# A change to a kernel

A Trainium2 kernel in raw Bass. Each change is traced through the code before it is run; then its result is given, and at the end why.

## The inputs

From the reference program:

~~~python
D_MODEL = 1024
BATCH = 1
SEQ = 2048
DEPTH = 1
CHUNK = 64
GM_BLOCK = 128
GM_HEADS = 4
GM_HEAD_DIM = 128
GM_DIM = GM_HEADS * GM_HEAD_DIM
HG_HEADS = 4
HG_DK = 128
HG_DV = 128
HG_FDIM = HG_HEADS * HG_DK
HG_IDIM = HG_HEADS * HG_DV
N_BRANCH = 2
D_FF = 2816
CONV_W = 3
EPS = 1e-6
TINY = 1e-30
LB_MAX = 0.999
IN_SIZES = (GM_DIM, GM_DIM, HG_FDIM, HG_FDIM, HG_IDIM, HG_IDIM, N_BRANCH * D_MODEL)
IN_COLS = 2 * GM_DIM + 2 * HG_FDIM + 2 * HG_IDIM + N_BRANCH * D_MODEL
kernel_name = "hybrid_gmlp_hgrn2_convffn_trunk"
_drawn_inputs = setup_inputs
def setup_inputs(seed: int = 0) -> dict:
    key = jax.random.key(seed)
    ks = jax.random.split(key, 20)
    f32 = jnp.float32
    def nrm(k, shape, scale):
        return jax.random.normal(k, shape, f32) * scale
    return {
        "x": nrm(ks[0], (BATCH, SEQ, D_MODEL), 1.0),
        "mix_norm": 1.0 + nrm(ks[1], (DEPTH, D_MODEL), 0.05),
        "w_in": nrm(ks[2], (DEPTH, D_MODEL, IN_COLS), D_MODEL ** -0.5),
        "gm_ln_g": 1.0 + nrm(ks[3], (DEPTH, GM_DIM), 0.05),
        "gm_ln_b": nrm(ks[4], (DEPTH, GM_DIM), 0.02),
        "gm_ws": nrm(ks[5], (DEPTH, GM_HEADS, GM_BLOCK, GM_BLOCK), GM_BLOCK ** -0.5),
        "gm_bs": 1.0 + nrm(ks[6], (DEPTH, GM_HEADS, GM_BLOCK), 0.1),
        "hg_lb_logits": nrm(ks[7], (DEPTH, HG_FDIM), 0.5),
        "hg_norm_g": 1.0 + nrm(ks[8], (DEPTH, HG_DV), 0.05),
        "w_br_gm": nrm(ks[9], (DEPTH, GM_DIM, D_MODEL), GM_DIM ** -0.5),
        "w_br_hg": nrm(ks[10], (DEPTH, HG_IDIM, D_MODEL), HG_IDIM ** -0.5),
        "w_out": nrm(ks[11], (DEPTH, D_MODEL, D_MODEL), D_MODEL ** -0.5),
        "ffn_norm": 1.0 + nrm(ks[12], (DEPTH, D_MODEL), 0.05),
        "w_up": nrm(ks[13], (DEPTH, D_MODEL, 2 * D_FF), D_MODEL ** -0.5),
        "conv_w": nrm(ks[14], (DEPTH, CONV_W, 2 * D_FF), CONV_W ** -0.5),
        "conv_b": nrm(ks[15], (DEPTH, 2 * D_FF), 0.02),
        "w_down": nrm(ks[16], (DEPTH, D_FF, D_MODEL), D_FF ** -0.5),
        "final_norm": 1.0 + nrm(ks[17], (D_MODEL,), 0.05),
    }
def setup_inputs(seed=0):
    import zlib
    import numpy as np
    out = dict(_drawn_inputs(seed))
    spreads = {}
    factors = {'gm_ln_g': 4.112,
     'gm_ln_b': 8.0,
     'hg_norm_g': 3.474,
     'conv_b': 4.232,
     'gm_bs': 2.955,
     'ffn_norm': 2.711}
    for name, (base, spread) in spreads.items():
        noise = np.random.default_rng([zlib.crc32(name.encode()), seed]).standard_normal(out[name].shape)
        drawn = base * np.exp(spread * noise) if base else spread * noise
        out[name] = __import__('jax').numpy.asarray(drawn.astype(out[name].dtype))
    for name, factor in factors.items():
        out[name] = (out[name] * factor).astype(out[name].dtype)
    return out
~~~

## The kernel

This version passes the check below. Parts that the changes do not touch are left out, as marked.

~~~python
import concourse.bass as bass
from concourse import mybir
F32 = mybir.dt.float32
F32R = mybir.dt.float32r
U32 = mybir.dt.uint32
ACT = mybir.ActivationFunctionType
ALU = mybir.AluOpType
P = 128
D = 1024
SEQ = 2048
TT = 512
NT = SEQ // TT
NC = TT // P
KD = D // P
NH = 4
FF = 2816
KF = FF // P
# ... lines 18 to 24 left out
U_HEAD = U_TOK + KD
# ... lines 26 to 32 left out
B_TOK = 1
B_HEAD = B_TOK + 1
# ... lines 35 to 37 left out
B_DOWN = B_UP + KF
B_TILE = B_DOWN + KD // 2 - B_TOK
# ... lines 40 to 43 left out
C_CW = C_HGN + 1
C_CB = C_CW + 3 * 2 * KF
N_PAR = C_CB + 2 * KF
class Steps:
    def __init__(self, sem, names, head_start=0):
        self.sem, self.names, self.n, self.head_start = sem, names, 0, head_start
    def did(self, name):
        assert self.names[self.n % len(self.names)] == name, (self.names[self.n % len(self.names)], name)
        self.n += 1
        return self.sem, 1
    def at(self, name, turn):
        return self.sem, turn * len(self.names) + (self.names.index(name) + 1 + self.head_start)
    def before(self, turn):
        return self.sem, turn * len(self.names) + self.head_start
def by_parity(ap):
    v = ap.rearrange("p (n a q) -> p n a q", a=2, q=P)
    return v[:, :, 0, :], v[:, :, 1, ::-1]
def parities(ap):
    v = ap.rearrange("p (a n q) -> p a n q", a=2, q=P)
    return v[:, 0, :, :], v[:, 1, :, :]
# ... lines 64 to 78 left out
def build(nc, x_t, w_units, par, masks_in, ident_in, gm_wt, ln_b, gm_bs, out):
# ... lines 80 to 90 left out
        at = top[0]
        top[0] += size
        return at
    BLK = TT * 4
# ... lines 95 to 112 left out
    lower = place("lower", [P, 4, NH])
# ... lines 114 to 118 left out
    scratch = place("scratch", [P, 8])
# ... lines 120 to 131 left out
    a_hi = place("a_hi", [P, NH, TT], F32R, arena)
    a_lo = place("a_lo", [P, NH, TT], F32R, arena + 4 * BLK)
    b_hi = place("b_hi", [P, NH, TT], F32R, arena + 8 * BLK)
    b_lo = place("b_lo", [P, NH, TT], F32R, arena + 12 * BLK)
# ... lines 136 to 139 left out
    qk, kp = place("qk", [P, TT], F32, y_at + BLK), place("kp", [P, TT], F32, y_at + 2 * BLK)
    qk_hi, qk_lo = (place(n, [P, TT], F32R, y_at + (13 + 2 * i) * BLK // 2) for i, n in enumerate(("qk_hi", "qk_lo")))
# ... lines 142 to 146 left out
    total = {}
    for s in LEVELS + [P]:
        total[s] = place(f"total{s}", [P, TT // s], F32, t_at)
# ... lines 150 to 158 left out
    og_act = place("og_act", [P, TT], F32, late)
    head_o = place("head_o", [P, TT], F32, late + BLK)
    rms_first = place("rms_first", [P, TT], F32, late + BLK)
    k_tok = place("k_tok", [P, TT], F32, late + 2 * BLK)
    scores = place("scores", [P, TT], F32, late + 3 * BLK)
# ... lines 164 to 168 left out
    sig_f, sig_nf, sig_q, sig_og = (temp(n, i) for i, n in enumerate(("sig_f", "sig_nf", "sig_q", "sig_og")))
    sq_hi, sq_lo = temp("sq_hi", 0, dt=F32R), temp("sq_lo", 2, dt=F32R)
    gm_mix, v_head = temp("gm_mix", 4), temp("v_head", 5)
    i_tok = place("i_tok", [P, NC, NH * P], F32, pool + 6 * SLOT)
    i_head = place("i_head", [P, TT])
# ... lines 174 to 188 left out
    bank = [nc.alloc_psum_tensor(f"bank{i}", [P, TT], F32) for i in range(8)]
    def sem(name):
        return nc.alloc_semaphore(name)
# ... lines 192 to 196 left out
    half_unit_in, half_hi_made = sem("half_unit_in"), sem("half_hi_made")
    back_made, sums_back = sem("back_made"), sem("sums_back")
    hx_hi_made, hx_lo_made, rms_spread = sem("hx_hi_made"), sem("hx_lo_made"), sem("rms_spread")
    raw_in = [sem("raw_in0"), sem("raw_in1")]
    hi_out = [sem("hi_out0"), sem("hi_out1")]
    lo_out = [sem("lo_out0"), sem("lo_out1")]
    both_in = [sem("both_in0"), sem("both_in1"), sem("both_in2")]
    hi_made, lo_made, unit_done = sem("hi_made"), sem("lo_made"), sem("unit_done")
# ... lines 205 to 220 stand in the diff
    out_act = Steps(sem("out_act"), ["sq0", "hi0", "sq1", "hi1"])
    out_dve = Steps(sem("out_dve"), [f"{n}{j}" for j in range(2) for n in ("f", "sum", "lo")], 1)
    ffn_pe, ffn_act = Steps(sem("ffn_pe"), ["spread"]), Steps(sem("ffn_act"), ["sum_hi", "rms"])
    ffn_dve = Steps(sem("ffn_dve"), ["sum_lo", "inv"])
    res_act = Steps(sem("res_act"), ["sq"])
    res_dve = Steps(sem("res_dve"), ["sum"], 1)
    zero_dve = Steps(sem("zero_dve"), ["scores", "sum_out", "sum_down", "sum_n"])
    first_ssq, first_diag, last_ssq, last_diag = sem("first_ssq"), sem("first_diag"), sem("last_ssq"), sem("last_diag")
    next_act, next_dve = Steps(sem("next_act"), ["sum_hi"]), Steps(sem("next_dve"), ["sum_lo"])
    norm_pe = Steps(sem("norm_pe"), ["spread"])
    norm_act = Steps(sem("norm_act"), ["rms"] + [f"hi{c}" for c in range(KD)])
    pre_act = Steps(sem("pre_act"), ["sq"])
    pre_dve = Steps(sem("pre_dve"), ["sum"], 1)
    names = ["inv", "f0"]
    for c in range(KD):
        names += ([f"f{c + 1}"] if c + 1 < KD else []) + [f"lo{c}"]
    norm_dve = Steps(sem("norm_dve"), names)
    up_tap, up_act = Steps(sem("up_tap"), ["c0", "c1"]), Steps(sem("up_act"), ["silu", "g_hi"])
    up_z = Steps(sem("up_z"), ["in0", "keep0", "in1", "keep1"])
    up_dve = Steps(sem("up_dve"), ["d0", "e0", "d1", "e1", "g", "g_lo"])
    half_done, last_add, last_sq = sem("half_done"), sem("last_add"), sem("last_sq")
    last_rms, last_inv, last_spread, last_out = sem("last_rms"), sem("last_inv"), sem("last_spread"), sem("last_out")
    HT = TT // 2
    tokens_of = [slice(n * HT, (n + 1) * HT) for n in range(2)]
    done_act, done_dve = Steps(sem("done_act"), ["sum_hi"]), Steps(sem("done_dve"), ["sum_lo"])
    fin_pe, fin_act = Steps(sem("fin_pe"), ["spread"]), Steps(sem("fin_act"), ["rms"])
    fin_dve = Steps(sem("fin_dve"), ["inv"] + [f"o{c}" for c in range(KD)], 1)
# ... lines 248 to 250 left out
    def par_dyn(c, i):
        return params[:, bass.ds(c + i, 1)]
    mask_of, at = {0: masks[:, 0:TT]}, TT
# ... lines 254 to 276 left out
    def _(sp):
        def load_raw(u):
            src = w_units[(u + KD // 2) % KD if u < U_HEAD else u]
            if u == 0:
                sp.dma_start(raw[0][:, 0:NC, :], src[:, 0:NC, :]).then_inc(half_unit_in, 16)
                sp.dma_start(raw[0][:, NC:KD, :], src[:, NC:KD, :]).then_inc(raw_in[0], 16)
# ... lines 283 to 380 left out
    def _(act):
# ... lines 382 to 396 left out
        def norm_rms(turn):
            if turn == 0:
                act.wait_ge(first_ssq, 1)
                act.activation(tok_n[:, 0, :], bank[5][:, 0:NC + 2], ACT.Sqrt, bias=eps[:, 0:1],
                               scale=1.0 / D).then_inc(*norm_act.did("rms"))
                return
            act.wait_ge(*norm_pe.at("spread", turn))
            act.activation(rms_next[:, :], bank[7][:, :], ACT.Sqrt, bias=eps[:, 0:1],
                           scale=1.0 / D).then_inc(*norm_act.did("rms"))
# ... lines 406 to 410 left out
        act.activation(lower[:, 1, :], lower[:, 0, :], ACT.Exp).then_inc(pro_act, 1)
        for j in range(2):
            act.sem_inc(evac[j], 1)
        def first_hi(c):
            act.wait_ge(x_first_in[c], 16)
            act.activation(hx_hi[:, c, :], x_in[:, c, :], ACT.Copy, scale=par_col(C_MIXN + c)).then_inc(hx_hi_made, 1)
        def first_weights(j):
            act.wait_ge(raw_in[j], 16)
            act.activation(w_hi[j], raw[j][:, :, :], ACT.Copy).then_inc(hi_made, 1)
        first_hi(0)
        act.wait_ge(half_unit_in, 16)
        act.activation(w_hi[0][:, 0:NC, :], raw[0][:, 0:NC, :], ACT.Copy).then_inc(half_hi_made, 1)
        act.wait_ge(raw_in[0], 16)
        act.activation(w_hi[0][:, NC:KD, :], raw[0][:, NC:KD, :], ACT.Copy).then_inc(hi_made, 1)
# ... lines 425 to 434 left out
        def final_rms(turn):
            act.wait_ge(*fin_pe.at("spread", turn))
            act.activation(rms_done[:, :], bank[5][:, :], ACT.Sqrt, bias=eps[:, 0:1],
                           scale=1.0 / D).then_inc(*fin_act.did("rms"))
        for t in range(0, NT):
            if t:
                act.wait_ge(*res_dve.before(t * KD))
                act.activation(r_hi[:, :], sum_r[:, :], ACT.Copy).then_inc(*done_act.did("sum_hi"))
            for u in range(4):
# ... lines 444 to 446 left out
                if t == 0:
# ... lines 448 to 457 left out
                    if u == 3:
                        act.wait_ge(*norm_pe.at("spread", 0))
                        act.activation(rms_first[:, :], bank[7][:, :], ACT.Copy).then_inc(rms_spread, 1)
                        act.wait_ge(*norm_dve.at("inv", 0))
            def by_rms(c):
                return tok_n[:, 1, c:c + 1] if t == 0 else 1.0
            for c in range(NC):
                freed = (evac[V_BANKS[c]], 1) if c >= 2 else tok_act.did(f"v{c}")
                act.activation(v_tok[:, c, :], bank[V_BANKS[c]][:, :], ACT.Gelu, scale=by_rms(c)).then_inc(*freed)
            for u in range(4, 8):
                if t == 0:
                    norm_hi(0, 2 * (u - 4), 2 * (u - 4) + 2)
                unit_behind(t, U_TOK + u)
            for c in range(NC):
                act.activation(i_tok[:, c, :], bank[4 + c][:, :], ACT.Copy,
                               scale=by_rms((0, 2, NC, NC + 1)[c])).then_inc(*tok_act.did(f"i{c}"))
# ... lines 474 to 479 stand in the diff
                act.wait_ge(*tok_act.at(f"i{NC - 1}", t))
                act.activation(blocks(i_head[:, :], P), i_tok[:, :, bass.ts(h, P)],
                               ACT.Copy).then_inc(*head_act.did("i_head"))
# ... lines 483 to 488 stand in the diff
                act.activation(qk_hi[:, :], qk[:, :], ACT.Copy).then_inc(*head_act.did("qk_hi"))
                unit_behind(t, U_HEAD + 2, u)
                if h == 0 and t:
                    act.wait_ge(out_sent, t * 16 * KD)
                act.activation(gate_a_head[:, h, :], bank[0][:, :], ACT.Sigmoid).then_inc(evac[0], 1)
                unit_behind(t, U_HEAD + 3, u)
                act.activation(sig_og[:, :], bank[1][:, :], ACT.Sigmoid).then_inc(*head_act.did("sig_og"))
# ... lines 496 to 502 stand in the diff
                act.activation(head_o[:, :], bank[4][:, :], ACT.Square).then_inc(*head_act.did("o_sq"))
                act.wait_ge(*head_act.at("o_sq", it))
                act.activation(sq_hi[:, :], head_o[:, :], ACT.Copy).then_inc(*head_act.did("sq_hi"))
# ... lines 506 to 511 stand in the diff
                unit_behind(t, U_MIX + 4 * p + 1)
                act.activation(gate_b[NH + p], bank[1][:, :], ACT.Sigmoid).then_inc(evac[1], 1)
                for j in range(2):
                    unit_behind(t, U_MIX + 4 * p + 2 + j)
            for p in range(0, KD // 2):
                it = t * (KD // 2) + p
                for j in range(2):
                    unit_behind(t, U_OUT + j, p * 2)
                    act.wait_ge(evac[j], t * B_TILE + p + (B_OUT + 1))
# ... lines 521 to 527 left out
                    act.activation(h_hi[:, p * 2 + j, :], h_f32[j][:, :], ACT.Copy).then_inc(*out_act.did(f"hi{j}"))
            act.wait_ge(*out_dve.before((t + 1) * (KD // 2)))
            act.activation(r_hi[:, :], sum_r[:, :], ACT.Copy).then_inc(*ffn_act.did("sum_hi"))
            unit_behind(t, U_UP)
            act.wait_ge(*ffn_pe.at("spread", t))
            act.activation(rms_inv[:, :], bank[5][:, :], ACT.Sqrt, bias=eps[:, 0:1],
                           scale=1.0 / D).then_inc(*ffn_act.did("rms"))
            def last_tap(f, j):
                act.wait_ge(evac[j], t * B_TILE + f + (B_UP + 1))
                if j == 0 and f:
                    act.wait_ge(*up_act.at("silu", t * KF + f - 1))
                act.activation(conv[j][:, :], z[j][:, 2:TT + 2], ACT.Identity, bias=par_col(C_CB + f + j * KF),
                               scale=par_col(C_CW + 4 * KF + f + j * KF)).then_inc(*up_tap.did(f"c{j}"))
# ... lines 541 to 543 left out
            def g_upper(f):
                act.wait_ge(*up_dve.at("g", t * KF + f))
                act.activation(g_hi[:, f, :], g_f32[:, :], ACT.Copy).then_inc(*up_act.did("g_hi"))
# ... lines 547 to 557 left out
            for p in range(KD // 2):
                for j in range(2):
                    if (t, p, j) == (NT - 1, KD // 2 - 1, 1):
                        continue
                    for part in range(3):
                        unit_behind(t, U_DOWN + 6 * p + 3 * j + part)
                        if t + 1 == NT:
                            continue
# ... lines 566 to 568 left out
                        if p == 1 and j == 1 and part == 2:
                            act.wait_ge(*pre_dve.before((t + 1) * KD + KD))
                            act.activation(n_hi[:, :], sum_n[:, :], ACT.Copy).then_inc(*next_act.did("sum_hi"))
# ... lines 572 to 580 left out
        for n in range(2):
# ... lines 582 to 584 left out
            act.activation(tok_r[:, 0, 2 * n:2 * n + 2], bank[4 + n][:, 0:2], ACT.Sqrt, bias=eps[:, 0:1],
                           scale=1.0 / D).then_inc(last_rms, 1)
    @block.vector
    def _(dve):
# ... lines 589 to 641 left out
        def first_lo(c):
            dve.wait_ge(hx_hi_made, c + 1)
            dve.scalar_tensor_tensor(out=hx_lo[:, c, :], in0=x_in[:, c, :], scalar=par_col(C_MIXN + c),
                                     in1=hx_hi[:, c, :].bitcast(F32), op0=ALU.mult,
                                     op1=ALU.subtract).then_inc(hx_lo_made, 1)
        def backwards(hi, lo):
            for dst, src in ((back_hi, hi), (back_lo, lo)):
                v = src[:, :, :].bitcast(F32).rearrange("p k (n a q) -> p k n a q", a=2, q=P)
                dve.tensor_copy(dst[:, :, :, :], v[:, :, :, 1, ::-1]).then_inc(back_made, 1)
# ... lines 651 to 656 left out
        dve.tensor_copy(blocks(sum_r[:, 0:TT // 2], P), by_parity(sum_n[:, :])[1]).then_inc(sums_back, 1)
# ... lines 658 to 663 left out
        def final_out(turn):
            dve.wait_ge(*done_act.at("sum_hi", turn))
            dve.tensor_tensor(r_lo[:, :], sum_r[:, :], r_hi[:, :].bitcast(F32), ALU.subtract).then_inc(*done_dve.did("sum_lo"))
# ... lines 667 to 669 left out
            dve.reciprocal(rms_done[:, :], rms_done[:, :]).then_inc(*fin_dve.did("inv"))
            dve.wait_ge(*fin_dve.at("inv", turn))
            for c in range(KD):
                dve.scalar_tensor_tensor(out=res[:, c, :], in0=res[:, c, :], scalar=par_col(C_FINN + c),
                                         in1=rms_done[:, :], op0=ALU.mult,
                                         op1=ALU.mult).then_inc(*fin_dve.did(f"o{c}"))
        for t in range(0, NT):
            dve.memset(scores[:, :], 0.0).then_inc(*zero_dve.did("scores"))
            if t:
                final_out(t - 1)
            for c in range(NC):
                if c < 2:
                    dve.wait_ge(*tok_act.at(f"v{c}", t))
                else:
                    dve.wait_ge(evac[V_BANKS[c]], t * B_TILE + B_HEAD)
                dve.bn_stats(out=stats[:, c, :], in_=v_tok[:, c, :]).then_inc(*ln_dve.did(f"bn{c}"))
            if t == 0:
                dve.wait_ge(consts_in, N_CONST)
                dve.wait_ge(pro_pe, 1)
                dve.tensor_tensor(gm_b[:, :, :], blocks(bank[3][:, :], P), blocks(bs_row[:, :], P),
                                  ALU.add).then_inc(pro_dve, 1)
# ... lines 691 to 693 left out
            dve.memset(scratch[:, 0:1], 0.0)
            for c in range(NC):
                dve.bn_aggr(out=moments[:, c, :], in_=stats[:, c, :]).then_inc(*ln_dve.did(f"ag{c}"))
            dve.wait_ge(*ln_act.at("std", t))
            dve.reciprocal(spreads[:, 1, :], spreads[:, 0, :]).then_inc(*ln_dve.did("inv"))
            def weights_lo(u):
                if t:
                    return
                dve.wait_ge(lo_made, u)
                dve.wait_ge(hi_made, u + 1)
# ... lines 704 to 709 stand in the diff
                next_lo = U_HEAD + 6 * h + 2
# ... lines 711 to 725 stand in the diff
                for n, (sig, q) in enumerate(zip(by_parity(sig_q[:, :]), by_parity(bank[1][:, :]))):
                    op = dve.tensor_tensor(parities(q0[:, :])[n], sig, q, ALU.mult)
# ... lines 728 to 733 stand in the diff
                def queries(s):
# ... lines 735 to 740 stand in the diff
                    if s == 16:
                        weights_lo(next_lo + 2)
                    t_l, t_r = (half_of(total[s][:, :], 1, n)[:, :, :, 0] for n in (False, True))
                    if s == 16:
                        dve.wait_ge(*head_act.at("qk_hi", it))
                        dve.tensor_tensor(qk_lo[:, :], qk[:, :], qk_hi[:, :].bitcast(F32),
                                          ALU.subtract).then_inc(*head_dve.did("qk_lo"))
                    k_l = interleaved(k_first[s][:, :], s)
                    dve.tensor_copy(k_l, half_of(kp[:, :], s, False)).then_inc(*head_dve.did(f"kc{s}"))
                    then(f"kc{s}")
                    dve.tensor_tensor(half_of(kp[:, :], s, False), k_l, spread(t_r, s),
                                      ALU.mult).then_inc(*head_dve.did(f"kl{2 * s}"))
                    dve.tensor_tensor(total[2 * s][:, :].rearrange("p (a n) -> p a n", a=2), t_l, t_r,
                                      ALU.mult).then_inc(*head_dve.did(f"t{2 * s}"))
                for s in LEVELS:
                    q_r = half_of(qp[:, :], s, True)
                    t_l = half_of(total[s][:, :], 1, False)[:, :, :, 0]
                    if s > 1:
                        then(f"qp{s}")
                        dve.tensor_copy(queries(s), q_r).then_inc(*head_dve.did(f"qr{s}"))
                    if s == 16:
                        dve.wait_ge(*head_act.at("sig_og", it))
                        dve.tensor_tensor(og_act[:, :], sig_og[:, :], bank[1][:, :], ALU.mult).then_inc(evac[1], 1)
                        weights_lo(next_lo + 3)
                    then(f"qr{s}")
                    dve.tensor_tensor(q_r, queries(s), spread(t_l, s), ALU.mult).then_inc(*head_dve.did(f"qp{2 * s}"))
                dve.wait_ge(*ln_dve.at("inv", t))
                for c in range(NC):
                    dve.tensor_scalar(v_head[:, c * P:(c + 1) * P], v_tok[:, c, bass.ts(h, P)], moments[:, c, 0:1],
                                      spreads[:, 1, c:c + 1], ALU.subtract, ALU.mult).then_inc(*head_dve.did(f"vh{c}"))
                for n, (s, made, before) in enumerate(((1, "s1", f"vh{NC - 1}"), (0, "s1", "m1"), (2, "s2_4", "m0"),
                                                       (4, "s2_4", "m2"), (8, "s8_16", "m4"), (16, "s8_16", "m8"),
                                                       (32, "s32_64", "m16"), (64, "s32_64", "m32"))):
                    dve.wait_ge(*zero_dve.at("scores", t))
                    dve.wait_ge(*head_pe.at(made, it))
                    then(before)
                    dve.memset(scratch[:, n:n + 1], 0.0)
                    if s:
                        dve.copy_predicated(half_of(scores[:, :], s, True),
                                            mask_of[s].rearrange("p (a n s) -> p a n s", a=2, s=s),
                                            level_out(s).rearrange("p (a n s) -> p a n s", a=2, s=s)).then_inc(*head_dve.did(f"m{s}"))
                    else:
                        dve.copy_predicated(scores[:, :], mask_of[0], bank[4][:, :]).then_inc(*head_dve.did("m0"))
                dve.tensor_copy(state[:, 0, :], carry[:, h, :]).then_inc(*head_dve.did("st0"))
                weights_lo(next_lo + 4)
# ... lines 786 to 791 stand in the diff
                                             op1=ALU.add).then_inc(*head_dve.did(f"st{c + 1}"))
                dve.wait_ge(*head_pe.at("mix", it))
                dve.scalar_tensor_tensor(out=blocks(gm_mix[:, :], P), in0=blocks(bank[3][:, :], P),
                                         scalar=par_dyn(C_LNG, h),
                                         in1=gm_b[:, bass.ds(h, 1), :].broadcast_to([P, NC, P]),
                                         op0=ALU.mult, op1=ALU.add).then_inc(*head_dve.did("mix"))
                dve.wait_ge(*head_act.at("sq_hi", it))
                dve.tensor_tensor(sq_lo[:, :], head_o[:, :], sq_hi[:, :].bitcast(F32),
                                  ALU.subtract).then_inc(*head_dve.did("sq_lo"))
                then("mix")
# ... lines 802 to 814 stand in the diff
                for n, o in enumerate(parities(head_o[:, :])):
                    og = og_act[:, :].rearrange("p (n a q) -> p n a q", a=2, q=P)[:, :, n, :]
# ... lines 817 to 827 stand in the diff
                def then(name):
                    dve.wait_ge(*mix_dve.at(name, t * (KD // 2) + p))
                if c >= NH:
                    dve.wait_ge(evac[1], t * B_TILE + (B_MIX + c - NH + 1))
                dve.wait_ge(unit_done, t * UNITS + (U_MIX + 4 * p + 2 + j + 1))
                dve.tensor_tensor(br_b[:, :], gate_b[c], bank[4 + j][:, :],
                                  ALU.mult).then_inc(*mix_dve.did(f"b{j}"))
                dve.tensor_tensor(br_a[:, :], gate_a[c], bank[6 + j][:, :],
                                  ALU.mult).then_inc(*mix_dve.did(f"a{j}"))
                then(f"a{j}")
                dve.tensor_tensor(y_f32[:, :], br_a[:, :], br_b[:, :], ALU.add).then_inc(*mix_dve.did(f"y{j}"))
                then(f"y{j}")
                dve.tensor_copy(y_hi[:, c, :], y_f32[:, :]).then_inc(*mix_dve.did(f"y_hi{j}"))
                then(f"y_hi{j}")
                dve.tensor_tensor(y_lo[:, c, :], y_f32[:, :], y_hi[:, c, :].bitcast(F32),
                                  ALU.subtract).then_inc(*mix_dve.did(f"y_lo{j}"))
            dve.memset(sum_r[:, :], 0.0).then_inc(*zero_dve.did("sum_out"))
            for p in range(0, KD // 2):
# ... lines 846 to 848 left out
                for j in range(2):
                    c = p * 2 + j
                    dve.wait_ge(unit_done, t * UNITS + p * 2 + (U_OUT + j + 1))
                    dve.tensor_tensor(res[:, c, :], res[:, c, :], bank[j][:, :], ALU.add).then_inc(evac[j], 1)
                    dve.wait_ge(evac[j], t * B_TILE + p + (B_OUT + 1))
                    dve.wait_ge(*out_dve.before(it))
                    dve.tensor_scalar(h_f32[j][:, :], res[:, c, :], par_dyn(C_FFNN + j, p * 2), None,
                                      ALU.mult).then_inc(*out_dve.did(f"f{j}"))
# ... lines 857 to 859 left out
                    dve.tensor_tensor(sum_r[:, :], sum_r[:, :], sq_r[:, :], ALU.add).then_inc(*out_dve.did(f"sum{j}"))
                    dve.wait_ge(*out_act.at(f"hi{j}", it))
                    dve.tensor_tensor(h_lo[:, c, :], h_f32[j][:, :], h_hi[:, c, :].bitcast(F32),
                                      ALU.subtract).then_inc(*out_dve.did(f"lo{j}"))
            dve.wait_ge(*out_dve.before((t + 1) * (KD // 2)))
            dve.wait_ge(*ffn_act.at("sum_hi", t))
            dve.tensor_tensor(r_lo[:, :], sum_r[:, :], r_hi[:, :].bitcast(F32), ALU.subtract).then_inc(*ffn_dve.did("sum_lo"))
            dve.wait_ge(*ffn_act.at("rms", t))
            dve.reciprocal(rms_inv[:, :], rms_inv[:, :]).then_inc(*ffn_dve.did("inv"))
            def column(f, j):
                it, col = t * KF + f, t * (2 * KF) + f + j * KF
                dve.wait_ge(unit_done, t * UNITS + f * 2 + (U_UP + j + 1))
                dve.wait_ge(*ffn_dve.at("inv", t))
                if it:
                    dve.wait_ge(*up_dve.at(f"e{j}", it - 1))
                dve.tensor_tensor(z[j][:, 2:TT + 2], bank[2 * (f % 2) + j][:, :], rms_inv[:, :], ALU.mult).then_inc(evac[j], 1)
                dve.tensor_scalar(z[j][:, 0:2], halo[:, col, :], 1.0, None, ALU.mult).then_inc(*up_z.did(f"in{j}"))
                dve.wait_ge(evac[j], t * B_TILE + f + (B_UP + 1))
                dve.tensor_scalar(halo[:, col + 2 * KF, :], z[j][:, TT:TT + 2], 1.0, None,
                                  ALU.mult).then_inc(*up_z.did(f"keep{j}"))
            def taps(f, j):
# ... lines 881 to 883 left out
                for tap, name in ((1, "d"), (0, "e")):
                    if tap == 0:
                        dve.wait_ge(*up_dve.at(f"d{j}", it))
                    dve.scalar_tensor_tensor(out=conv[j][:, :], in0=z[j][:, tap:TT + tap],
                                             scalar=par_col(C_CW + 2 * KF * tap + f + j * KF), in1=conv[j][:, :],
                                             op0=ALU.mult, op1=ALU.add).then_inc(*up_dve.did(f"{name}{j}"))
# ... lines 890 to 963 left out
    def _(pe):
        def products(t, u, i, dst, rhs_hi, rhs_lo, n, first=True, last=True, off=0, ready=None, done=True,
# ... lines 966 to 968 left out
            if ready is None:
                weights_here(pe, t, u, False)
                for k in range(n):
                    pe.matmul(dst, w_hi[slot][:, off + k, :], rhs_hi(k), start=first and k == 0, stop=False)
                    pe.matmul(dst, w_hi[slot][:, off + k, :], rhs_lo(k), start=False, stop=False)
# ... lines 974 to 977 left out
                for k in range(n):
                    mm = pe.matmul(dst, w_lo[slot][:, off + k, :], rhs_hi(k), start=False, stop=last and k == n - 1)
            else:
                weights_here(pe, t, u, True)
                for k in range(n):
                    pe.wait_ge(*ready[0](k))
                    pe.matmul(dst, w_hi[slot][:, off + k, :], rhs_hi(k), start=first and k == 0, stop=False)
                    pe.matmul(dst, w_lo[slot][:, off + k, :], rhs_hi(k), start=False, stop=False)
                    pe.wait_ge(*ready[1](k))
                    mm = pe.matmul(dst, w_hi[slot][:, off + k, :], rhs_lo(k), start=False, stop=last and k == n - 1)
            if done:
                mm.then_inc(unit_done, 1)
        def from_h(t, u, i, b, uses, ready=None, to=None, within=None, of=None):
            pe.wait_ge(evac[b], uses)
            products(t, u, i, bank[b if to is None else to][:, :], lambda k: h_hi[:, k, :], lambda k: h_lo[:, k, :], KD, ready=ready,
                     within=within, of=of)
        def token_sums(dst, sums):
            for c in range(NC):
                mm = pe.matmul(dst[:, c:c + 1], sums[:, c * P:(c + 1) * P], ones[:, 0:1], start=True, stop=True)
            return mm
        def norm_spread(dst, diag, made, pe_steps):
            pe.wait_ge(made, 1)
            pe.matmul(dst[:, :], ones[:, :], diag[:, :], start=True, stop=True).then_inc(*pe_steps.did("spread"))
        def sums_spread(dst, hi, lo, made, pe_steps):
            pe.wait_ge(*made)
            pe.matmul(dst[:, :], ones_r[:, :], hi[:, :], start=True, stop=False)
            pe.matmul(dst[:, :], ones_r[:, :], lo[:, :], start=False, stop=True).then_inc(*pe_steps.did("spread"))
# ... lines 1005 to 1008 left out
        def for_tokens(t, n, dst, is_v):
# ... lines 1010 to 1014 left out
            for k in range(2 * n, 2 * n + 2):
                cols = slice((k % 2) * NC, (k % 2 + 1) * NC)
                w = [w_hi[slot][:, cols, :], w_lo[slot][:, cols, :]]
                if is_v:
                    pe.wait_ge(*norm_act.at(f"hi{k}", t))
                    pe.wait_ge(*norm_dve.at(f"lo{k}", t))
                for c in range(NC):
                    hi, lo = (columns(*of, k, c, is_v) for of in ((h_hi, back_hi), (h_lo, back_lo)))
                    if is_v and k == 0 and c >= 2:
                        pe.wait_ge(evac[V_BANKS[c]], t * B_TILE + B_TOK)
                    pe.matmul(dst[c][:, :], hi, w[0], start=k == 0, stop=False)
# ... lines 1026 to 1033 stand in the diff
            for pair in range(NC // 2):
                dst, q_r = (ap.rearrange("p (a n) -> p a n", a=2)[:, :, pair * P // 2:(pair + 1) * P // 2]
                            for ap in (level_out(s), q_right[s][:, :]))
                mm = pe.matmul(dst, k_first[s][:, pair * P:(pair + 1) * P], q_r, start=True, stop=True)
            return mm
        def for_first_tokens(n, dst, is_v):
            slot, n4 = slot_of(0, U_TOK + n), n % 4
            if n:
                weights_here(pe, 0, U_TOK + n, False)
# ... lines 1043 to 1046 left out
            for lower in range(2):
                if lower:
                    weights_here(pe, 0, U_TOK + n, True)
                for k in range(2 * n4, 2 * n4 + 2):
                    cols = slice((k % 2) * NC, (k % 2 + 1) * NC)
                    if n == 0 and k == 1:
                        weights_here(pe, 0, U_TOK, False)
                    if is_v and not lower:
                        pe.wait_ge(hx_hi_made, k + 1)
                        pe.wait_ge(hx_lo_made, k + 1)
                    for c in range(NC):
                        hi, lo = (columns(*of, k, c, is_v) for of in ((hx_hi, back_hi), (hx_lo, back_lo)))
                        if lower:
                            mm = pe.matmul(dst[c][:, :], hi, w_lo[slot][:, cols, :], start=False, stop=k == KD - 1)
                            continue
                        if is_v and k == 0 and c >= 2:
                            pe.wait_ge(evac[V_BANKS[c]], B_TOK)
                        if n == 4 and k == 0 and c == NC - 1:
                            pe.wait_ge(rms_spread, 1)
                        pe.matmul(dst[c][:, :], hi, w_hi[slot][:, cols, :], start=k == 0, stop=False)
                        pe.matmul(dst[c][:, :], lo, w_hi[slot][:, cols, :], start=False, stop=False)
            mm.then_inc(unit_done, 1)
# ... lines 1069 to 1071 left out
        for t in range(0, NT):
            for n in range(4):
                if t == 0:
                    for_first_tokens(n, [bank[b] for b in V_BANKS], True)
                    if n == 2:
# ... lines 1077 to 1079 left out
                        for c in range(NC // 2):
                            mm = pe.matmul(bank[5][:, NC + c:NC + c + 1], sum_r[:, c * P:(c + 1) * P], ones[:, 0:1],
                                           start=True, stop=True)
                        mm.then_inc(first_ssq, 1)
                    if n == 3:
                        norm_spread(bank[7], diag_n, first_diag, norm_pe)
                    continue
# ... lines 1087 to 1096 left out
            if t == 0:
                pe.wait_ge(pro_pool, 3)
                for h in range(NH):
                    mm = pe.matmul(bank[3][:, h * P:(h + 1) * P], lnb_row[:, h * P:(h + 1) * P], gm_w[:, h, :],
                                   start=True, stop=True)
                mm.then_inc(pro_pe, 1)
                pe.wait_ge(*norm_act.at(f"hi{KD - 1}", 0))
                pe.wait_ge(*norm_dve.at(f"lo{KD - 1}", 0))
            def o_sum(h):
                pe.wait_ge(*head_act.at("sq_hi", t * NH + h))
                pe.matmul(bank[5][:, :], ones_r[:, :], sq_hi[:, :], start=True, stop=False)
                pe.wait_ge(*head_dve.at("sq_lo", t * NH + h))
                pe.matmul(bank[5][:, :], ones_r[:, :], sq_lo[:, :], start=False, stop=True).then_inc(*head_pe.did("o_sum"))
            for h in range(0, NH):
                it = t * NH + h
                u = h * 6
                used = t * B_TILE + h * 3 + B_HEAD
                from_h(t, U_HEAD, u, 0, used, within=o_sum if h else None, of=h - 1)
                from_h(t, U_HEAD + 1, u, 1, used)
                from_h(t, U_HEAD + 2, u, 0, used + 1)
# ... lines 1117 to 1122 stand in the diff
                pe.matmul(bank[4][:, :], ones_r[:, :], qk_hi[:, :], start=True, stop=False)
                pe.wait_ge(*head_dve.at("qk_lo", it))
# ... lines 1125 to 1131 stand in the diff
                    pe.wait_ge(*head_dve.at(f"qr{b}", it))
                    level(b).then_inc(*head_pe.did(f"s{a}_{b}"))
                from_h(t, U_HEAD + 5, u, 1, used + 2)
# ... lines 1135 to 1147 stand in the diff
                for c in range(NC):
                    cols = slice(c * P, (c + 1) * P)
                    mm = pe.matmul(bank[3][:, cols], v_head[:, cols], gm_w[:, h, :], start=True, stop=True)
                mm.then_inc(*head_pe.did("mix"))
            def gates(u, uses):
                for j in range(2):
                    from_h(t, U_MIX + j, u, j, uses, within=o_sum if u == 0 and j == 0 else None, of=NH - 1)
            def branches(j, u):
                products(t, U_MIX + 2 + j, u, bank[4 + j][:, :], lambda k: b_hi[:, k, :],
                         lambda k: b_lo[:, k, :], NH, done=False)
# ... lines 1158 to 1164 stand in the diff
                gates(p * 4, t * B_TILE + p + B_MIX)
                for j in range(2):
                    pe.wait_ge(*mix_dve.at(f"a{j}", t * (KD // 2) + p - 1))
                    branches(j, p * 4)
            def project(i, uses, ready=None):
                for j in range(2):
                    pe.wait_ge(evac[j], uses)
                    products(t, U_OUT + j, i, bank[j][:, :], lambda k: y_hi[:, k, :], lambda k: y_lo[:, k, :], KD,
                             ready=ready if j == 0 else None)
            project(0, t * B_TILE + B_OUT, (lambda k: mix_dve.at(f"y_hi{k % 2}", t * (KD // 2) + k // 2),
                                            lambda k: mix_dve.at(f"y_lo{k % 2}", t * (KD // 2) + k // 2)))
            for p in range(1, KD // 2):
                project(p * 2, t * B_TILE + p + B_OUT)
            def pair(k):
                return t * (KD // 2) + k // 2
            from_h(t, U_UP, 0, 0, t * B_TILE + B_UP, (lambda k: out_act.at(f"hi{k % 2}", pair(k)),
                                                      lambda k: out_dve.at(f"lo{k % 2}", pair(k))))
            sums_spread(bank[5], r_hi, r_lo, ffn_dve.at("sum_lo", t), ffn_pe)
            pe.wait_ge(evac[1], t * B_TILE + B_UP)
# ... lines 1184 to 1187 left out
            for f in range(1, KF):
                for j in range(2):
                    from_h(t, U_UP + j, f * 2, j, t * B_TILE + (f - 1) + B_UP, to=2 * (f % 2) + j)
# ... lines 1191 to 1199 left out
            for c in range(KD - (t == NT - 1)):
                pe.wait_ge(evac[c % 2], t * B_TILE + (B_DOWN + c // 2 - (c < 2)))
                down(c, 0, up_dve.at("g_lo", t * KF + (KF - 1)) if c == 0 else None)
                if c == 4 and t + 1 < NT:
                    sums_spread(bank[7], n_hi, n_lo, next_dve.at("sum_lo", t), norm_pe)
        def last_sums(n):
            pe.wait_ge(*res_dve.before(NT * KD - 1))
            pe.wait_ge(last_sq, n + 1)
            for c in range(2):
                at = slice((2 * n + c) * P, (2 * n + c + 1) * P)
                pe.matmul(bank[4 + n][:, c:c + 1], sum_r[:, at], ones[:, 0:1], start=True, stop=False)
                mm = pe.matmul(bank[4 + n][:, c:c + 1], sq_r[:, at], ones[:, 0:1], start=False, stop=True)
            mm.then_inc(last_ssq, 1)
# ... lines 1213 to 1215 left out
        pe.wait_ge(evac[1], (NT - 1) * B_TILE + (B_DOWN + KD // 2 - 1))
        for n in range(2):
            for part in range(3):
                u, a, b = U_DOWN + 3 * (KD - 1) + part, DOWN_SPLIT[part], DOWN_SPLIT[part + 1]
                slot = slot_of(NT - 1, u)
                weights_here(pe, NT - 1, u, True)
# ... lines 1222 to 1224 left out
                for k in range(b - a):
                    mm = pe.matmul(bank[1 + n][:, 0:HT], w_lo[slot][:, k, :], g_hi[:, a + k, tokens_of[n]], start=False,
# ... lines 1227 to 1240 left out
def _units(inputs):
    import numpy as np
    def unit(w, col, k0=0, k1=None):
# ... lines 1244 to 1250 left out
    for at in (i_at, v_at):
# ... lines 1252 to 1286 left out
def kernel(**inputs):
# ... lines 1288 to 1294 left out
    for at, a in ((C_MIXN, inputs["mix_norm"][0]), (C_FFNN, inputs["ffn_norm"][0]), (C_FINN, inputs["final_norm"]),
                  (C_LB, inputs["hg_lb_logits"][0]), (C_LNG, inputs["gm_ln_g"][0]), (C_HGN, inputs["hg_norm_g"][0]),
                  (C_CW, inputs["conv_w"][0]), (C_CB, inputs["conv_b"][0])):
        cols = _columns(a)
# ... lines 1299 to 1317 left out
~~~

## The check

Each version is built for the chip and then run in the instruction-level simulator with its race detector on. The run must end, and the outputs must be finite and agree with the reference within bounds. A version can fail by a data race, a semaphore race, a deadlock, NaN or inf, wrong values, a read of memory that it has not written, or a refusal by the build. The simulator fills memory that was never written with NaN and refuses most reads of bytes that still belong to an earlier tile.

## Change 1, to the kernel above

~~~diff
--- before.py
+++ after.py
@@ -205,16 +205,17 @@
     evac = [sem("evac0"), sem("evac1")]
     N_CONST = 16 * 3
     tok_act = Steps(sem("tok_act"), ["v0", "v1"] + [f"i{c}" for c in range(NC)])
-    head_act = Steps(sem("head_act"), ["i_head", "sig_f", "sig_q", "qk_hi", "sig_og", "k_tok", "o_sq", "sq_hi", "o_rms"])
+    head_act = Steps(sem("head_act"), ["i_head", "sig_f", "forget", "k", "sig_q", "qk_hi", "sig_og", "k_tok", "o_sq", "sq_hi", "o_rms", "a_hi"])
     head_pe = Steps(sem("head_pe"), ["s1", "k_tok", "s2_4", "s8_16", "s32_64", "update", "o", "mix", "o_sum"])
-    names = ["forget", "floor", "qk", "qp1", "qr1"]
+    names = ["floor", "qk", "qp1", "qr1"]
     for s in LEVELS:
         names += (["qk_lo"] if s == 16 else []) + [f"kc{s}", f"kl{2 * s}", f"t{2 * s}"]
     for s in LEVELS:
         names += ([f"qr{s}"] if s > 1 else []) + [f"qp{2 * s}"]
-    head_dve = Steps(sem("head_dve"), ["k"] + names + [f"vh{c}" for c in range(NC)]
+    head_dve = Steps(sem("head_dve"), names + [f"vh{c}" for c in range(NC)]
                      + ["m1", "m0", "m2", "m4", "m8", "m16", "m32", "m64", "st0", "st1", "st2", "st3", "st4",
-                        "mix", "sq_lo", "a", "a_hi", "a_lo", "inv", "unit", "b", "b_hi", "b_lo"])
+                        "mix", "sq_lo", "a", "inv", "a_lo", "unit", "b"])
+    b_act, b_dve = Steps(sem("b_act"), ["b_hi"]), Steps(sem("b_dve"), ["b_lo"])
     ln_dve = Steps(sem("ln_dve"), [f"bn{c}" for c in range(NC)] + [f"ag{c}" for c in range(NC)] + ["inv"])
     ln_act = Steps(sem("ln_act"), ["std"])
     mix_dve = Steps(sem("mix_dve"), [f"{n}{j}" for j in range(2) for n in ("b", "a", "y", "y_hi", "y_lo")], 1)
@@ -474,6 +475,9 @@
             act.wait_ge(*ln_dve.at(f"ag{NC - 1}", t))
             act.activation(spreads[:, 0, :], moments[:, :, 1], ACT.Sqrt, bias=eps[:, 0:1]).then_inc(*ln_act.did("std"))
             act.wait_ge(pro_dve, 8)
+            def b_upper(h):
+                act.wait_ge(*head_dve.at("b", t * NH + h))
+                act.activation(b_hi[:, h, :], og_act[:, :], ACT.Copy).then_inc(*b_act.did("b_hi"))
             for h in range(0, NH):
                 it = t * NH + h
                 u = h * 6
@@ -483,6 +487,17 @@
                 unit_behind(t, U_HEAD, u)
                 act.activation(sig_f[:, :], bank[0][:, :], ACT.Sigmoid).then_inc(*head_act.did("sig_f"))
                 act.activation(sig_nf[:, :], bank[0][:, :], ACT.Sigmoid, scale=-1.0).then_inc(evac[0], 1)
+                keep = lower[:, 3, bass.ds(h, 1)]
+                act.wait_ge(*head_act.at("sig_f", it))
+                for dst, src in zip(parities(total[1][:, :]), by_parity(sig_f[:, :])):
+                    op = act.activation(dst, src, ACT.Identity, bias=lower[:, 2, bass.ds(h, 1)], scale=keep)
+                op.then_inc(*head_act.did("forget"))
+                act.wait_ge(evac[0], t * B_TILE + h * 3 + B_HEAD + 1)
+                for dst, src in zip(parities(kp[:, :]), by_parity(sig_nf[:, :])):
+                    op = act.activation(dst, src, ACT.Copy, scale=keep)
+                op.then_inc(*head_act.did("k"))
+                if h:
+                    b_upper(h - 1)
                 unit_behind(t, U_HEAD + 1, u)
                 act.activation(sig_q[:, :], bank[1][:, :], ACT.Sigmoid).then_inc(*head_act.did("sig_q"))
                 act.wait_ge(*head_dve.at("qk", it))
@@ -496,7 +511,8 @@
                 unit_behind(t, U_HEAD + 4, u)
                 act.activation(gate_b_head[:, h, :], bank[0][:, :], ACT.Sigmoid).then_inc(evac[0], 1)
                 act.wait_ge(*head_pe.at("k_tok", it))
-                act.activation(k_tok[:, :], bank[2][:, :], ACT.Copy).then_inc(*head_act.did("k_tok"))
+                tokens = (NC - (t == NT - 1)) * P
+                act.activation(k_tok[:, 0:tokens], bank[2][:, 0:tokens], ACT.Copy).then_inc(*head_act.did("k_tok"))
                 unit_behind(t, U_HEAD + 5, u)
                 act.activation(u_act[:, h, :], bank[1][:, :], ACT.Gelu).then_inc(evac[1], 1)
                 act.wait_ge(*head_pe.at("o", it))
@@ -506,6 +522,9 @@
                 act.wait_ge(*head_pe.at("o_sum", it))
                 act.activation(head_o[:, :], bank[5][:, :], ACT.Sqrt, bias=eps[:, 0:1],
                                scale=1.0 / P).then_inc(*head_act.did("o_rms"))
+                act.wait_ge(*head_dve.at("a", it))
+                act.activation(a_hi[:, h, :], gm_mix[:, :], ACT.Copy).then_inc(*head_act.did("a_hi"))
+            b_upper(NH - 1)
             for p in range(KD // 2):
                 unit_behind(t, U_MIX + 4 * p)
                 act.activation(gate_a[NH + p], bank[0][:, :], ACT.Sigmoid).then_inc(evac[0], 1)
@@ -704,6 +723,10 @@
                 dve.wait_ge(lo_out[u % 2], 16 * (u // 2))
                 dve.tensor_tensor(w_lo[u % 2], raw[u % 2][:, :, :], w_hi[u % 2].bitcast(F32),
                                   ALU.subtract).then_inc(lo_made, 1)
+            def b_lower(h):
+                dve.wait_ge(*b_act.at("b_hi", t * NH + h))
+                dve.tensor_tensor(b_lo[:, h, :], og_act[:, :], b_hi[:, h, :].bitcast(F32),
+                                  ALU.subtract).then_inc(*b_dve.did("b_lo"))
             for h in range(0, NH):
                 it = t * NH + h
                 used = t * B_TILE + h * 3 + B_HEAD
@@ -711,15 +734,7 @@
                 keep = lower[:, 3, bass.ds(h, 1)]
                 def then(name):
                     dve.wait_ge(*head_dve.at(name, it))
-                dve.wait_ge(evac[0], used + 1)
-                for dst, src in zip(parities(kp[:, :]), by_parity(sig_nf[:, :])):
-                    op = dve.tensor_scalar(dst, src, keep, None, ALU.mult)
-                op.then_inc(*head_dve.did("k"))
-                dve.wait_ge(*head_act.at("sig_f", it))
-                for dst, src in zip(parities(total[1][:, :]), by_parity(sig_f[:, :])):
-                    op = dve.tensor_scalar(dst, src, keep, lower[:, 2, bass.ds(h, 1)], ALU.mult, ALU.add)
-                op.then_inc(*head_dve.did("forget"))
-                then("forget")
+                dve.wait_ge(*head_act.at("forget", it))
                 dve.tensor_scalar(total[1][:, :], total[1][:, :], TINY, None, ALU.max).then_inc(*head_dve.did("floor"))
                 weights_lo(next_lo)
                 dve.wait_ge(*head_act.at("sig_q", it))
@@ -728,6 +743,7 @@
                 op.then_inc(evac[1], 1)
                 then("floor")
                 dve.wait_ge(evac[1], used + 1)
+                dve.wait_ge(*head_act.at("k", it))
                 dve.tensor_tensor(qk[:, :], q0[:, :], kp[:, :], ALU.mult).then_inc(*head_dve.did("qk"))
                 dve.tensor_tensor(qp[:, :], q0[:, :], total[1][:, :], ALU.mult).then_inc(*head_dve.did("qp1"))
                 then("qp1")
@@ -735,6 +751,8 @@
                     return q_right[s][:, :].rearrange("p (a n s) -> p a n s", a=2, s=s)
                 dve.tensor_copy(queries(1), half_of(qp[:, :], 1, True)).then_inc(*head_dve.did("qr1"))
                 weights_lo(next_lo + 1)
+                if h:
+                    b_lower(h - 1)
                 for s in LEVELS:
                     if s > 1:
                         then(f"t{s}")
@@ -786,6 +804,9 @@
                 dve.wait_ge(*head_pe.at("update", it))
                 for c in range(NC):
                     then(f"st{c}")
+                    if (t, c) == (NT - 1, NC - 1):
+                        dve.memset(scratch[:, 0:1], 0.0).then_inc(*head_dve.did(f"st{c + 1}"))
+                        continue
                     dve.scalar_tensor_tensor(out=state[:, c + 1, :] if c + 1 < NC else carry[:, h, :],
                                              in0=state[:, c, :], scalar=total[P][:, lain(c):lain(c) + 1],
                                              in1=bank[2][:, lain(c) * P:(lain(c) + 1) * P], op0=ALU.mult,
@@ -802,13 +823,12 @@
                 dve.wait_ge(evac[1], used + 3)
                 dve.tensor_tensor(gm_mix[:, :], gm_mix[:, :], u_act[:, h, :], ALU.mult).then_inc(*head_dve.did("a"))
                 then("a")
-                dve.tensor_scalar(a_hi[:, h, :], gm_mix[:, :], 1.0, None, ALU.mult).then_inc(*head_dve.did("a_hi"))
-                then("a_hi")
-                dve.tensor_tensor(a_lo[:, h, :], gm_mix[:, :], a_hi[:, h, :].bitcast(F32),
-                                  ALU.subtract).then_inc(*head_dve.did("a_lo"))
                 weights_lo(next_lo + 5)
                 dve.wait_ge(*head_act.at("o_rms", it))
                 dve.reciprocal(head_o[:, :], head_o[:, :]).then_inc(*head_dve.did("inv"))
+                dve.wait_ge(*head_act.at("a_hi", it))
+                dve.tensor_tensor(a_lo[:, h, :], gm_mix[:, :], a_hi[:, h, :].bitcast(F32),
+                                  ALU.subtract).then_inc(*head_dve.did("a_lo"))
                 then("inv")
                 dve.tensor_tensor(head_o[:, :], head_o[:, :], bank[4][:, :], ALU.mult).then_inc(*head_dve.did("unit"))
                 then("unit")
@@ -817,11 +837,7 @@
                     op = dve.scalar_tensor_tensor(out=og, in0=o[:, :, ::-1] if n else o, scalar=par_col(C_HGN), in1=og,
                                                   op0=ALU.mult, op1=ALU.mult)
                 op.then_inc(*head_dve.did("b"))
-                then("b")
-                dve.tensor_scalar(b_hi[:, h, :], og_act[:, :], 1.0, None, ALU.mult).then_inc(*head_dve.did("b_hi"))
-                then("b_hi")
-                dve.tensor_tensor(b_lo[:, h, :], og_act[:, :], b_hi[:, h, :].bitcast(F32),
-                                  ALU.subtract).then_inc(*head_dve.did("b_lo"))
+            b_lower(NH - 1)
             dve.wait_ge(evac[0], t * B_TILE + B_MIX)
             for c in range(KD):
                 p, j = c // 2, c % 2
@@ -1026,8 +1042,8 @@
                     pe.matmul(dst[c][:, :], hi, w[1], start=False, stop=False)
                     mm = pe.matmul(dst[c][:, :], lo, w[0], start=False, stop=k == KD - 1)
             mm.then_inc(unit_done, 1)
-        def flip(dst, src):
-            for c in range(NC):
+        def flip(dst, src, chunks):
+            for c in range(chunks):
                 mm = pe.transpose(dst[:, c * P:(c + 1) * P], src[:, c * P:(c + 1) * P], ident[:, :])
             return mm
         def level(s):
@@ -1117,6 +1133,7 @@
                 from_h(t, U_HEAD + 3, u, 1, used + 1)
                 pe.wait_ge(*tok_act.at(f"i{NC - 1}", t))
                 pe.wait_ge(*head_dve.at("qr1", it))
+                pe.wait_ge(*head_act.at("k", it))
                 pe.wait_ge(*head_dve.at("kc1", it))
                 level(1)
                 pe.wait_ge(*head_act.at("qk_hi", it))
@@ -1125,7 +1142,7 @@
                 pe.matmul(bank[4][:, :], ones_r[:, :], qk_lo[:, :], start=False, stop=True).then_inc(*head_pe.did("s1"))
                 from_h(t, U_HEAD + 4, u, 0, used + 2)
                 pe.wait_ge(*head_dve.at(f"kl{P}", it))
-                flip(bank[2], kp).then_inc(*head_pe.did("k_tok"))
+                flip(bank[2], kp, NC - (t == NT - 1)).then_inc(*head_pe.did("k_tok"))
                 for a, b in ((2, 4), (8, 16), (32, 64)):
                     pe.wait_ge(*head_dve.at(f"qr{a}", it))
                     level(a)
@@ -1135,13 +1152,16 @@
                 pe.wait_ge(*head_dve.at("m64", it))
                 pe.wait_ge(*head_act.at("k_tok", it))
                 pe.wait_ge(*head_act.at("i_head", it))
-                for c in range(NC):
+                for c in range(NC - (t == NT - 1)):
                     cols = slice(c * P, (c + 1) * P)
                     mm = pe.matmul(bank[2][:, cols], k_tok[:, cols], i_head[:, cols], start=True, stop=True)
                 mm.then_inc(*head_pe.did("update"))
                 for c in range(NC):
                     cols = slice(lain(c) * P, (lain(c) + 1) * P)
-                    pe.matmul(bank[4][:, cols], i_head[:, cols], scores[:, cols], start=True, stop=False)
+                    none_yet = t == 0 and c == 0
+                    mm = pe.matmul(bank[4][:, cols], i_head[:, cols], scores[:, cols], start=True, stop=none_yet)
+                    if none_yet:
+                        continue
                     pe.wait_ge(*head_dve.at(f"st{c}", it))
                     mm = pe.matmul(bank[4][:, cols], state[:, c, :], qp[:, cols], start=False, stop=True)
                 mm.then_inc(*head_pe.did("o"))
@@ -1158,7 +1178,7 @@
                 products(t, U_MIX + 2 + j, u, bank[6 + j][:, :], lambda k: a_hi[:, k, :],
                          lambda k: a_lo[:, k, :], NH, off=NH)
             gates(0, t * B_TILE + B_MIX)
-            pe.wait_ge(*head_dve.at("b_lo", t * NH + (NH - 1)))
+            pe.wait_ge(*b_dve.at("b_lo", t * NH + (NH - 1)))
             for j in range(2):
                 branches(j, 0)
             for p in range(1, KD // 2):
~~~

### Trace

1. The diff, hunk by hunk.
 - Semaphore lists: `head_act` gains "forget", "k" and "a_hi". `head_dve` loses "k", "forget", "a_hi", "b_hi" and "b_lo", and "inv" now stands before "a_lo". New `b_act` and `b_dve` each have one name.
 - ACT: `b_upper` is defined. It writes `b_hi` from `og_act`.
 - ACT head start: writes `total[1]` from `sig_f` and `kp` from `sig_nf`, then calls `b_upper(h - 1)`.
 - ACT `k_tok`: only 384 columns on the last tile.
 - ACT head end: `a_hi` from `gm_mix`; `b_upper(NH - 1)` after the loop.
 - DVE: `b_lower` defined; the `kp` and `total[1]` writes are removed; waits on "forget" and "k" added; `b_lower(h - 1)` follows `weights_lo(next_lo + 1)`.
 - DVE state: the last update of the last tile becomes a scratch memset.
 - DVE tail: `a_lo` moves after "inv"; `b_hi` and `b_lo` are removed there; `b_lower(NH - 1)` after the loop.
 - PE: `flip` takes a chunk count; a "k" wait is added; the last tile has three update matmuls; the state matmul is skipped for t=0, c=0; `branches` wait on `b_dve`.

2. Do the emitted names match the lists? ACT emits i_head, sig_f, forget, k, sig_q, qk_hi, sig_og, k_tok, o_sq, sq_hi, o_rms, a_hi, which are 12 in list order. `b_upper` counts on `b_act`, and `sig_nf` on `evac[0]`, so neither disturbs it. DVE emits floor, qk, qp1, qr1, the level names, vh, m, st, mix, sq_lo, a, inv, a_lo, unit, b, in list order. The memset still counts `st4`. The assertion in `did` holds.

3. Are `forget` and `k` legal and ordered behind their sources? `parities(total[1])` gives [128,2,128], and `by_parity(sig_f)` the same shape, reversed for the odd half. `scale` is a [P,1] column, as in `first_hi`, and `bias` a [P,1] column, as in `last_tap`; the Trainium skill's ScalarE page allows per-partition pointer operands for both. `act.wait_ge(*head_act.at("sig_f", it))` covers the first source. For `sig_nf`, the wait is `t * B_TILE + h * 3 + B_HEAD + 1`: with B_HEAD = 2, t=0 this is 3, 6, 9, 12 for h=0..3, which is `used + 1`, the value its own increment reaches. Later increments of `evac[0]` in the head come from ACT afterwards, so no other increment can meet it. The arithmetic keep·sig + lower is the removed one, with the TINY floor still on DVE.

4. Has `lower[:, 2:4]` been written before ACT reads it? The producer lines are left out. `act.wait_ge(pro_dve, 8)` stands before the head loop, and the `gm_b` increment of `pro_dve` comes late in the prologue; the printed lines show no gap, though which increment makes the eighth is unseen.

5. Can ACT overwrite `total[1]` or `kp` while head h−1 still reads them? ACT ends head h−1 with `act.wait_ge(*head_dve.at("a", t * NH + h))`. That count lies past every qp, kl, t and st step, so the DVE reads are over. After "a", DVE touches head_o, gm_mix and og_act only. PE reads `kp` in `flip`; ACT waited for `head_pe` "k_tok" in head h−1. Across tiles, ACT has passed the mixing, output and down units through `unit_behind`, and the statistics through `ln_dve` ag3. `sig_f` shares slot 0 with `sq_hi`: ACT's `o_rms` waited for `o_sum`, which waited for `sq_lo`. Both buffers are free.

6. Who orders the new writes before readers? DVE "floor" waits on "forget". "qk" waits on "k" before reading `kp`, and kc, kl follow on DVE. PE waits on "k" before `flip`, and `kl128` covers the halves DVE rewrote. All readers stand behind the writer.

7. Is `a_hi` safe? ACT waits for "a" (gm_mix complete) and writes; DVE waits for "a_hi" before `a_lo`. The next write of `gm_mix` is the next head's "mix" on DVE, after that wait. In head 0 of a later tile, PE's earlier reads of `a_hi` have ended because ACT waited for those units.

8. Is `og_act` overwritten before `b_upper(h-1)` reads it? The next write is in the second level loop at s=16. Before it, DVE runs `b_lower(h - 1)`, which waits for `b_act` at it−1, value it. The ACT read is therefore over. For h=3 both run before the mixing. `head_o` is rewritten by `o_sq` of head h only after state and scores, far behind "b" of h−1.

9. Does one `b_lo` wait cover all four operands in `branches`? `b_dve.at("b_lo", 3)` is 4 at t=0, 8 at t=1, 16 at t=3. `b_lower(3)` follows `b_hi(3)`, which follows "b" of head 3, whose `head_dve` count includes every `a_lo`; `a_lo` follows `a_hi`. It also follows "unit", the DVE read of bank 4, so `branches` may write bank 4. The dropped step loses nothing.

10. Can the new waits close a cycle? At h=1, ACT waits for "b" of head 0 before `sig_q`. DVE's "b" needs `o_rms` and `a_hi`, both earlier on ACT. `o_rms` needs `o_sum(0)`, inside PE's first unit of head 1, which needs `sq_hi` and `sq_lo`; `sq_lo` precedes "a" on DVE. `weights_lo(next_lo + 5)` now precedes `a_lo`; for h=0 it needs the upper weights of unit U_HEAD+7. The call inside `unit_behind` is left out, but `weights_lo` already preceded "inv" in the passing order, and ACT's program before `o_rms` is unchanged there. Then DVE needs `sig_q` of head 1, which ACT issues after `b_upper(0)`. At h=3 `o_sum(3)` lies in gates(0), U_MIX, whose weights come earlier. No cycle appears.

11. Do the last-tile cuts drop a needed value? `parities` puts time block 2n+a at position 2a+n, so time chunk 3 sits at position 3, the last. `flip`, the copy and the updates do 0..2. States st1..st3 use times 0, 1, 2, at positions 0, 2, 1: all produced. The skipped fourth update would have fed only `carry`, and no tile follows. `k_tok[:, 384:512]` and bank 2's last columns get no reader. The memset's scratch cell has no reader shown.

12. Does the t=0, c=0 skip hold? The carried state is zero before the first tile, so dropping state×qp changes nothing if `carry` starts at zero (its initialisation is left out, but the recurrence needs it). With `stop=none_yet` the group ends after one matmul. c=1 opens with `start=True` and clears the bits in bank 4, yet column group 0 is finished, so nothing is lost (the Trainium skill's PSUM page). The last `mm` is c=3, so "o" follows all. The dropped st0 wait guarded nothing else here: `m64` was awaited, and qp is read first at c=1 behind st1.

13. Weighing: no fault emerges. The riskiest new access is ACT's write of `total[1]` and `kp` at the head start, closed by the "a" wait at the end of the previous head; the residue of doubt is the unseen prologue order for `lower` and the unseen arena overlays. The forecast is a pass.

Verdict before the run: it passes the check (chance of passing: 85 in 100).

### Result

The version passed the check.

## Why change 1 passed

A near version deadlocked:

~~~text
DeadlockException: Deadlock detected!
simulate(): machine quiescent with 17 timeline(s) still parked — deadlock:
  core 0 I-12548: parked on SemWait { wait: SyncWait { sync_type: semaphore, id: 143, ant_name: Some("b_dve"), wait_mode: sem_ge_imm, wait_value: Some(4), wait_reg: None }, receive_overhead_ns: 12 }
  core 0 I-2007: parked on SemWait { wait: SyncWait { sync_type: semaphore, id: 133, ant_name: Some("hi_made"), wait_mode: sem_ge_imm, wait_value: Some(37), wait_reg: None }, receive_overhead_ns: 8 }
[cut]
~~~

From that version to this one:

~~~diff
--- before.py
+++ after.py
@@ -744,4 +744,5 @@
                 then("floor")
                 dve.wait_ge(evac[1], used + 1)
+                dve.wait_ge(*head_act.at("k", it))
                 dve.tensor_tensor(qk[:, :], q0[:, :], kp[:, :], ALU.mult).then_inc(*head_dve.did("qk"))
                 dve.tensor_tensor(qp[:, :], q0[:, :], total[1][:, :], ALU.mult).then_inc(*head_dve.did("qp1"))
@@ -751,4 +752,6 @@
                 dve.tensor_copy(queries(1), half_of(qp[:, :], 1, True)).then_inc(*head_dve.did("qr1"))
                 weights_lo(next_lo + 1)
+                if h:
+                    b_lower(h - 1)
                 for s in LEVELS:
                     if s > 1:
~~~

The tightest place is the count behind `pe.wait_ge(*b_dve.at("b_lo", t * NH + (NH - 1)))`. `b_dve` has one name, so at t=0 this waits for 4, then 8, 12 and 16. The passing version supplies four increments a tile: `b_lower(h - 1)` under `if h:` gives three, for heads 0, 1 and 2, and `b_lower(NH - 1)` after the loop gives the fourth.

The near version lacks the in-loop call. `b_dve` then gets one increment in tile 0, so the wait for 4 cannot be met. The message prints this: `b_dve`, `wait_value: Some(4)`. That wait is likely PE's before `branches(j, 0)`; the message does not name the engine. The wait on `hi_made` for 37 is likely downstream of it. The rule comes from the code (`Steps.at` counts increments) and the message.

The in-loop call also writes `b_lo` for heads 0 to 2 from `og_act`, before DVE overwrites it in the second level loop; that ACT has read `og_act` by then is already covered by DVE's earlier wait for "sig_q", which ACT issues after `b_upper(h - 1)`.

The other added line is a wait of DVE for "k" before reading `kp`, which DVE's earlier wait for "sig_q", the next name in `head_act`, already covers. No run of a version lacking only that line is shown.

On a chip. No chip run of this version is shown, and a pass in the simulator leaves that open.

The trace in hindsight. The forecast was right. Step 9 decided it: it got the waited values 4, 8 and 16. Step 8 placed the in-loop `b_lower(h - 1)`, but no step totalled three in-loop calls plus one.

Step 5 is false in "After "a", DVE touches head_o, gm_mix and og_act only": DVE also runs `weights_lo(next_lo + 5)` in tile 0, writes `a_lo`, and reads `a_hi` and `bank[4]`. None is `total[1]` or `kp`, so the finding stands. Step 5 also misquotes the wait: the code has `act.wait_ge(*head_dve.at("a", it))`, which is the same count within its own head, and the `a_hi` write follows it.

Step 10 is false in "ACT's program before `o_rms` is unchanged there": "forget" and "k" were added before it, and `b_upper(h - 1)` for h above 0.

Steps 4, 10, 11 and 12 rested on left-out lines: the `lower` prologue, `unit_behind`, `lain` and the start of `carry`. The pass settles these doubts for the simulator.

To carry over. When a per-iteration write moves to a delayed call in the next iteration plus one call after the loop, count the increments per tile from both call sites against the value the consumer waits for.
